# A change to a kernel

A Trainium2 kernel in raw Bass. Each change is traced through the code before it is run; then its result is given, and at the end why.

## The inputs

From the reference program:

~~~python
D_MODEL = 1024
BATCH = 1
SEQ = 512
DEPTH = 1
CHUNK = 64
N_META = 16
META_PAD = (CHUNK - N_META % CHUNK) % CHUNK
RMS_EPS = 1e-6
GLA_HEADS = 4
GLA_DK = D_MODEL // 8
GLA_DV = D_MODEL // 4
GLA_GATE_RANK = 16
GLA_GATE_NORM = 16.0
GLA_QK = GLA_HEADS * GLA_DK
GLA_VW = GLA_HEADS * GLA_DV
SSD_D_INNER = 2 * D_MODEL
SSD_HEADDIM = 64
SSD_HEADS = SSD_D_INNER // SSD_HEADDIM
SSD_GROUPS = 4
SSD_HPG = SSD_HEADS // SSD_GROUPS
SSD_STATE = 128
SSD_CONV = 4
SSD_BC = SSD_GROUPS * SSD_STATE
SSD_XBC = SSD_D_INNER + 2 * SSD_BC
PEER_HEADS = 8
PEER_N_KEYS = 128
PEER_N_EXPERTS = PEER_N_KEYS * PEER_N_KEYS
PEER_KEY_DIM = 256
PEER_HALF = PEER_KEY_DIM // 2
PEER_TOPK = 16
PEER_BLOCK = 256
IN_SPLITS = (GLA_QK, GLA_QK, GLA_VW, GLA_VW, GLA_GATE_RANK, SSD_D_INNER, SSD_XBC, SSD_HEADS, D_MODEL, D_MODEL)
IN_WIDTH = GLA_QK * 2 + GLA_VW * 2 + GLA_GATE_RANK + SSD_D_INNER + SSD_XBC + SSD_HEADS + 2 * D_MODEL
MIX_W = D_MODEL
HEAD_DIM = 64
ATTN_W = MIX_W // 2
def setup_inputs(seed=0):
    out = dict(first_inputs(seed))
    for name, value in second_inputs(seed + 1).items():
        if name != "x":
            out[name + "_2"] = value
    return out
def setup_inputs(seed=0):
    import zlib
    import numpy as np
    out = dict(_drawn_inputs(seed))
    spreads = {}
    factors = {'attn_sinks_2': 5.375,
     'mix_post_norm_2': 3.501,
     'ffn_pre_norm_2': 3.547,
     'conv_b_2': 6.953,
     'ffn_post_norm_2': 4.627}
    for name, (base, spread) in spreads.items():
        noise = np.random.default_rng([zlib.crc32(name.encode()), seed]).standard_normal(out[name].shape)
        drawn = base * np.exp(spread * noise) if base else spread * noise
        out[name] = __import__('jax').numpy.asarray(drawn.astype(out[name].dtype))
    for name, factor in factors.items():
        out[name] = (out[name] * factor).astype(out[name].dtype)
    return out
~~~

## The kernel

This version passes the check below. Parts that the changes do not touch are left out, as marked.

~~~python
from contextlib import ExitStack
import numpy as np
import concourse.bass as bass
from concourse import mybir
F32 = mybir.dt.float32
F32R = mybir.dt.float32r
U32 = mybir.dt.uint32
ALU = mybir.AluOpType
ACT = mybir.ActivationFunctionType
AX = mybir.AxisListType.X
P = 128
D = 1024
KD = D // P
SEQ = 512
META = 16
L = META + SEQ
NB = SEQ // P
CH = 64
EPS = 1e-6
RING = 4
GLA_HEADS, GLA_DK, GLA_DV, GATE_RANK = 4, 128, 256, 16
SSD_GROUPS, SSD_HPG, SSD_HD = 4, 8, 64
SSD_HEADS = SSD_GROUPS * SSD_HPG
PEER_HEADS, KEYS, TOPK = 8, 128, 16
# ... lines 25 to 32 left out
def places(widths):
    at, out = 0, {}
# ... lines 35 to 74 left out
class Core:
# ... lines 76 to 81 left out
    def sems(self, phase, names):
        self.in_use += [self.nc.alloc_semaphore(name=f"{phase}_{n}") for n in names.split()]
        return self.in_use[-len(names.split()):]
# ... lines 85 to 99 left out
def load_phase(k, name, pairs):
    (loaded,) = k.sems(name, "loaded")
# ... lines 102 to 107 left out
def store_phase(k, name, to, source):
    (stored,) = k.sems(name, "stored")
# ... lines 110 to 114 left out
def norm_phase(k, name, src, dst, weight, groups, tiles, n, add=None):
# ... lines 116 to 118 left out
    squared, square_used, summed, root, recip, scaled = k.sems(name, "squared square_used summed root recip scaled")
    with ExitStack() as ctx:
# ... lines 121 to 126 left out
        with nc.Block() as block:
# ... lines 128 to 156 left out
            def _(dve):
                nc.vector.memset(eps[:], EPS).then_inc(scaled, 1)
                done = 1
                for g in range(groups):
# ... lines 161 to 165 left out
                    for t in range(tiles):
                        m = g * tiles + t
                        if weight is None:
                            nc.vector.tensor_tensor(dst[:, m, :], src[:, m, :], rstd[:, g % 2, :],
                                                    ALU.mult).then_inc(scaled, 1)
                        else:
                            nc.vector.scalar_tensor_tensor(dst[:, m, :], src[:, m, :], weight[:, m:m + 1],
                                                           rstd[:, g % 2, :], ALU.mult, ALU.mult).then_inc(scaled, 1)
# ... lines 174 to 182 left out
def split_phase(k, name, src, pair, tiles):
    nc = k.nc
    high_done, low_done = k.sems(name, "high_done low_done")
    high, low = pair
    with nc.Block() as block:
# ... lines 188 to 192 left out
        def _(dve):
            for t in range(tiles):
                dve.wait_ge(high_done, t + 1)
                nc.vector.tensor_tensor(low[:, t, :], src[:, t, :], high[:, t, :].bitcast(F32), ALU.subtract).then_inc(low_done, 1)
def product_phase(k, name, w_dram, x, kt, mt, n, finish, dst=None, other=None, at=0, source=None, silu_from=None):
# ... lines 198 to 204 left out
    product, psum_read, gate_out, written, high_done, low_done = k.sems(
        name, "product psum_read gate_out written high_done low_done")
    x_high, x_low, x_low_pool = k.sems(name, "x_high x_low x_low_pool") if source is not None else (None,) * 3
    w_in = k.sems(name, " ".join(f"w_in{r}" for r in range(raws)))
    gated = finish in ("times_silu", "times_gate", "gate_add")
    func = {"silu": ACT.Silu, "times_silu": ACT.Silu, "times_gate": ACT.Sigmoid, "gate_add": ACT.Sigmoid}.get(finish, ACT.Copy)
    with ExitStack() as ctx:
        def sb(nm, shape, dt=F32):
            return ctx.enter_context(nc.sbuf_tensor(f"{name}_{nm}", shape, dt))
# ... lines 214 to 223 left out
        def split_source(engine, op, tiles, done):
            if source is not None:
                for t in tiles:
                    engine.wait_ge(x_high, t + 1)
                    op(x[1][:, t, :], source[:, t, :], x[0][:, t, :].bitcast(F32), ALU.subtract).then_inc(done, 1)
        with nc.Block() as block:
# ... lines 230 to 241 left out
            def _(pe):
# ... lines 243 to 246 left out
                with pe.Fori(0, mt // U) as g:
                    for r in range(U):
                        pe.wait_ge(low_done, g * U + (r + 1 + raws))
                        pe.wait_ge(psum_read, g * U + (r + 1))
                        for c in range(kt):
                            cols = slice(c * P, (c + 1) * P)
# ... lines 253 to 263 left out
            def finish_tile(dve, g, r):
# ... lines 265 to 268 left out
                elif gated:
                    dve.wait_ge(psum_read, m + (1 + per))
                    if finish == "gate_add":
                        nc.vector.tensor_tensor(temp2[:], temp[:, r % 2, :], flat(other, m), ALU.mult).then_inc(gate_out, 1)
# ... lines 273 to 275 left out
                    else:
                        nc.vector.tensor_tensor(flat(dst, m), flat(dst, m), temp[:, r % 2, :], ALU.mult).then_inc(gate_out, 1)
# ... lines 278 to 322 left out
def small_products_phase(k, name, hn, w_low, low, w_dt, dt_raw):
    nc = k.nc
    done, evicted = k.sems(name, "done evicted")
# ... lines 326 to 352 left out
def gla_phase(k, name, hn, low, gate_w, wq, wk, wv, o):
    nc = k.nc
    SC = GLA_DK ** -0.5
    (q_in, k_in, v_in, q_done, k_done, v_done, gate_done, gate_abs, gate_exp, gate_ln, lg_done, g_done, g_last, e_done, to_last,
     prod, kdt_done, att_done, kdt_ready, v_ready, kv_done, state, att_copy, att_ready, o_done, o_out, head_gate, cleared,
     high_done, low_done) = k.sems(
        name, "q_in k_in v_in q_done k_done v_done gate_done gate_abs gate_exp gate_ln lg_done g_done g_last e_done to_last prod "
              "kdt_done att_done kdt_ready v_ready kv_done state att_copy att_ready o_done o_out head_gate cleared high_done low_done")
    with ExitStack() as ctx:
        def sb(n, shape):
            return ctx.enter_context(nc.sbuf_tensor(f"{name}_{n}", shape, F32))
# ... lines 364 to 374 left out
        B = k.banks
# ... lines 376 to 379 left out
        def state_bank(c):
            if c == 0:
                return B[:, 1, 0:256]
            bank, at = 4 + 2 * ((c - 1) % 2) + (c - 1) // 4, ((c - 1) // 2 % 2) * 256
            return B[:, bank, at:at + 256]
        with nc.Block() as block:
# ... lines 386 to 398 left out
            def _(pe):
                pe.sem_inc(v_done, 1)
                pe.sem_inc(gate_done, 1)
                with pe.Fori(0, GLA_HEADS) as h:
# ... lines 403 to 408 left out
                    for i, sem in enumerate((q_done, k_done)):
# ... lines 410 to 422 left out
                    for b in range(NB + 1):
                        cols = block_cols(b) if b < NB else slice(0, P)
# ... lines 425 to 436 left out
                    for c in range(1, 9):
                        b, half = (c - 1) // 2, (c - 1) % 2
# ... lines 439 to 446 left out
                    for c in range(8):
                        b, half = (c - 1) // 2, (c - 1) % 2
                        rows = slice(0, META) if c == 0 else slice(half * CH, half * CH + CH)
# ... lines 450 to 500 left out
            def _(dve):
                nc.vector.memset(att[:], 0.0).then_inc(cleared, 1)
                dve.wait_ge(cleared, 1)
                with dve.Fori(0, GLA_HEADS) as h:
# ... lines 505 to 512 left out
                    nc.vector.scalar_tensor_tensor(lg[:], B[:, 6, :], 0.0, ab[:], ALU.min, ALU.subtract).then_inc(lg_done, 1)
# ... lines 514 to 521 left out
                    for to, bank, sc, e in ((qe, 0, SC, e_pos), (qn, 0, SC, e_neg), (kn, 2, 1.0, e_neg), (ke, 2, 1.0, e_pos),
# ... lines 523 to 525 left out
                        nc.vector.scalar_tensor_tensor(to[:].rearrange(two, h=2), B[:, bank:bank + 2, 0:264], sc,
                                                       e[:].rearrange(two, h=2), ALU.mult, ALU.mult).then_inc(prod, 1)
# ... lines 528 to 538 left out
                    for c in range(1, 8):
                        dve.wait_ge(state, h * 8 + c)
                        kv = state_bank(c)
                        nc.vector.scalar_tensor_tensor(S[:, c, :], S[:, c - 1, :], e_pos[:, META + c * CH - 1:META + c * CH],
                                                       kv, ALU.mult, ALU.add).then_inc(state, 1)
def ssd_prep_phase(k, name, dt, bias, a_log, acum, e_acum, to_end, e_total, e_total_m):
    nc = k.nc
    B = k.banks
    (biased, abs_done, u_done, v, neg, sums, diff, e_diff, exps) = k.sems(
# ... lines 548 to 550 left out
    with ExitStack() as ctx:
        def sb(nm):
            return ctx.enter_context(nc.sbuf_tensor(f"{name}_{nm}", [P, n], F32))
# ... lines 554 to 557 left out
        with nc.Block() as block:
            @block.vector
            def _(dve):
                done = [0]
                def step(ins):
                    ins.then_inc(v, 1)
                    done[0] += 1
                    dve.wait_ge(v, done[0])
# ... lines 566 to 579 left out
                nc.vector.scalar_tensor_tensor(a[:].rearrange("p (b n) -> p b n", n=SSD_HEADS), dt[:], -1.0,
                                               ea[:, 0:SSD_HEADS].unsqueeze(1).to_broadcast([P, NB + 1, SSD_HEADS]),
                                               ALU.mult, ALU.mult).then_inc(neg, 1)
# ... lines 583 to 587 left out
                nc.vector.tensor_tensor(to_end_f[:, 0:nx], B[:, 1, 0:nx], acum_f[:, 0:nx], ALU.subtract).then_inc(diff, 1)
                nc.vector.tensor_tensor(to_end_f[0:META, nx:n], B[0:META, 1, nx:n], acum_f[0:META, nx:n],
                                        ALU.subtract).then_inc(diff, 1)
# ... lines 591 to 593 left out
            def _(act):
# ... lines 595 to 602 left out
                for half in range(2):
                    nc.scalar.activation(e_total[:, half].rearrange(flat), B[:, 2 + half, 0:nx], ACT.Exp).then_inc(exps, 1)
# ... lines 605 to 617 left out
def ssd_phase(k, name, hn, w_xbc, conv, skip, dt, acum, e_acum, to_end, e_total, e_total_m, y, spare):
    nc = k.nc
    B = k.banks
    T, H, HD = 6, SSD_HPG, SSD_HD
    SIDE = {0: (0, 1), 1: (2, 3), 2: (4,)}
    LOW_AFTER = {1: (2,), 3: (3,), 4: (4, 5)}
    w_in = k.sems(name, "w_in0 w_in1 w_in2")
    (high_done, low_done, params, product, raw_out, tap, act_done, skipped, x_turned, x_used, b_turned, b_out, cb_done, diag, row_done,
     diff, absd, seg, m_ready, kv_done, decayed, state, inter_scaled, y_done, y_tok, y_turned, y_out, passed, passed_pool) = k.sems(
        name, "high_done low_done params product raw_out tap act_done skipped x_turned x_used b_turned b_out cb_done diag row_done "
              "diff absd seg m_ready kv_done decayed state inter_scaled y_done y_tok y_turned y_out passed passed_pool")
    with ExitStack() as ctx:
        def sb(n, shape):
            return ctx.enter_context(nc.sbuf_tensor(f"{name}_{n}", shape, F32))
# ... lines 632 to 649 left out
        with nc.Block() as block:
# ... lines 651 to 661 left out
            def _(pool):
# ... lines 663 to 669 left out
                with pool.Fori(0, SSD_GROUPS) as g:
# ... lines 671 to 684 left out
                    for j in range(4):
                        pool.wait_ge(act_done, g * T + j + 3)
                        pool.sem_inc(passed_pool, 1)
                        nc.gpsimd.tensor_scalar(xd[:, j, :], xc[:, 2 + j, :], dg[:, j:j + 1], None, ALU.mult).then_inc(skipped, 1)
# ... lines 689 to 691 left out
            def _(pe):
                pe.sem_inc(product, 2)
                pe.sem_inc(row_done, 2)
                with pe.Fori(0, SSD_GROUPS) as g:
                    def row_part(b):
# ... lines 697 to 701 left out
                        nc.tensor.matmul(B[r, 6 + b % 2, 0:H * n], k.const("same")[r, r] if b < NB else k.const("ones")[r, r],
                                         X[r, b % 2, 0:H * n], start=True, stop=True).then_inc(row_done, 1)
# ... lines 704 to 722 left out
                    for c in range(1, 9):
                        b, half = (c - 1) // 2, (c - 1) % 2
                        nc.tensor.matmul(B[half * CH:half * CH + CH, 3, b * CH:b * CH + CH], xc[:, 0, chunk_cols(c)],
# ... lines 726 to 738 left out
                    def state_part(c):
                        b, half = (c - 1) // 2, (c - 1) % 2
                        rr = meta if c == 0 else slice(half * CH, half * CH + CH)
# ... lines 742 to 760 left out
                    for b in range(NB + 1):
# ... lines 762 to 765 left out
                        for h in range(H):
# ... lines 767 to 785 left out
            def _(act):
                with act.Fori(0, SSD_GROUPS) as g:
# ... lines 788 to 790 left out
                    def decays(b):
                        r, n = (full, HD) if b < NB else (meta, META)
                        act.wait_ge(diff, g * 5 + b + 1)
                        nc.scalar.activation(M[r, b, 0:H * n], M[r, b, 0:H * n], ACT.Abs).then_inc(absd, 1)
                        act.wait_ge(absd, g * 5 + b + 1)
                        nc.scalar.activation(M[r, b, 0:H * n], M[r, b, 0:H * n], ACT.Exp, scale=-1.0).then_inc(seg, 1)
# ... lines 797 to 815 left out
            def _(dve):
# ... lines 817 to 824 left out
                with dve.Fori(0, SSD_GROUPS) as g:
                    def convolve(j):
# ... lines 827 to 830 left out
                        nc.vector.tensor_scalar(to, x, cw[:, j, 3:4], cw[:, j, 4:5], ALU.mult, ALU.add).then_inc(tap, 1)
                        for s in (1, 2, 3):
                            dve.wait_ge(tap, g * 24 + 4 * j + s + 1)
                            nc.vector.scalar_tensor_tensor(to[:, s:L], x[:, 0:L - s], cw[:, j, 3 - s:4 - s], to[:, s:L],
                                                           ALU.mult, ALU.add).then_inc(tap, 1)
                    def difference(b):
                        r, n = (full, HD) if b < NB else (meta, META)
                        dve.wait_ge(row_done, g * 5 + b + 3)
                        nc.vector.tensor_tensor(heads(M[r, b, 0:H * n], n), heads(B[r, 6 + b % 2, 0:H * n], n),
                                                of(acum, r, b, g, n), ALU.subtract).then_inc(diff, 1)
# ... lines 841 to 847 left out
                    for b in range(NB + 1):
# ... lines 849 to 853 left out
                        nc.vector.tensor_tensor(heads(M[r, b, 0:H * n], n), heads(M[r, b, 0:H * n], n),
                                                cb.unsqueeze(1).to_broadcast([r.stop, H, n]), ALU.mult).then_inc(m_ready, 1)
                    for b in range(NB + 1):
                        r = full if b < NB else meta
                        dve.wait_ge(x_turned, g * 5 + b + 1)
                        for to, by in ((xdt, dt), (xend, to_end)):
                            nc.vector.tensor_tensor(heads(to[r, b, :]), heads(B[r, 6 + b % 2, :]), of(by, r, b, g), ALU.mult
                                                    ).then_inc(x_used, 1)
                    def new_state(c):
                        b, half = (c - 1) // 2, (c - 1) % 2
# ... lines 864 to 868 left out
                        by = e_total[:, half, b, bass.ds(g * H, H)].unsqueeze(2).to_broadcast([P, H, HD])
                        nc.vector.tensor_tensor(heads(decay[:]), heads(S[:, (c - 1) % 4, :]), by, ALU.mult).then_inc(decayed, 1)
# ... lines 871 to 874 left out
                    def add_skip(b):
                        cols, n = (block_cols(b), P) if b < NB else (meta, META)
                        dve.wait_ge(skipped, g * 4 + 4)
                        dve.wait_ge(y_turned, g * 5 + b + 1)
                        nc.vector.tensor_tensor(y[:, bass.ds(g * 4, 4), cols], xd[:, :, cols],
                                                B[:, 4 + b % 2, 0:4 * n].rearrange("p (j n) -> p j n", j=4), ALU.add
                                                ).then_inc(y_out, 1)
                    for b in range(NB + 1):
# ... lines 883 to 887 left out
                        if b < NB:
                            nc.vector.tensor_tensor(heads(yt[r, b % 2, :]), heads(B[r, before, :]), of(e_acum, r, b, g), ALU.mult
# ... lines 890 to 895 left out
                            new_state(3 + 2 * b)
                        if b > 0:
                            add_skip(b - 1)
                        if b in (NB - 2, NB - 1):
                            split(g + 1, b - NB + 2)
                    add_skip(NB)
# ... lines 902 to 913 stand in the diff
    H, SIDES = PEER_HEADS, 2 * PEER_HEADS
    LOW = -3.0e38
    TILES = KEYS
    HALVES = 2 * NB
    GROUPS = HALF // PER
    STORES = 8
    KEYS_PART = KEYS // STORES
    (scored, scores_out, steps, passed, exp_need, exp_done, turned, chosen_out, hot_done, spread_done, copied,
     u_high, u_low, u_done, gelu, v_high, v_low, v_done, a_full, a_high, a_low, added) = k.sems(
        name, "scored scores_out steps passed exp_need exp_done turned chosen_out hot_done spread_done copied "
# ... lines 924 to 941 stand in the diff
        ah, al = sb("ah", [P, 2, SEQ], F32R), sb("al", [P, 2, SEQ], F32R)
        weights = picked[:, 2, :].rearrange("p (h n) -> p h n", h=H)
        iota, iota16 = k.const("iota"), k.const("iota16")
        def block_of(b):
            return slice(b * P, (b + 1) * P)
        with nc.Block() as program:
            @program.sync
            def _(sp):
                def store_part(half, part):
                    if part == 0:
                        sp.wait_ge(copied, (half + 1) * GROUPS)
                    r = slice(part * KEYS_PART, (part + 1) * KEYS_PART)
                    sp.dma_start(w_dram[r, :, half * HALF:(half + 1) * HALF].rearrange("i j n -> j i n"), out[:, r, :]
                                 ).then_inc(w_stored, 16)
                for t in range(TILES):
                    if t >= RING:
# ... lines 958 to 964 stand in the diff
                def others(g, r, base):
                    sp.dma_start(ws[:, r, :], w_dram[bass.ds(g * RING + r, 1)].rearrange("a p n -> (a p) n")).then_inc(ws_in[r], 16)
                    sp.dma_start(es[:, r, :], early[bass.ds(g * RING + r, 1)].rearrange("a p n -> (a p) n")).then_inc(es_in[r], 16)
                sp.wait_ge(chosen_out, NB)
                sp.wait_ge(w_stored, 16 * STORES * HALVES)
# ... lines 970 to 983 left out
            def _(pe):
                def score(b):
                    if b:
                        pe.wait_ge(scores_out, b)
                    for r in range(SIDES):
                        last = nc.tensor.matmul(B[:, 4 + r // 4, (r % 4) * KEYS:(r % 4 + 1) * KEYS], q[:, r, block_of(b)],
                                                keys[:, r, :], start=True, stop=True)
                    last.then_inc(scored, 1)
                def spread(n):
                    pe.wait_ge(hot_done, n + 1)
# ... lines 994 to 1001 stand in the diff
                    if b == 0:
                        pe.wait_ge(scores_out, NB)
                    else:
                        pe.wait_ge(chosen_out, b)
                    for j in range(3):
# ... lines 1007 to 1009 left out
                for t in range(TILES):
                    groups = spread_groups(t)
                    if groups and groups[0] % (2 * GROUPS) == 0:
                        turn(groups[0] // (2 * GROUPS))
                    pe.wait_ge(u_low, t + 1)
                    if t >= 2:
                        pe.wait_ge(gelu, t - 1)
                    for c in range(KD):
                        last = product3(nc, B[:, t % 2, :], [a[:, t % 2, c * P:(c + 1) * P] for a in (high, low)],
# ... lines 1019 to 1026 stand in the diff
                    order = range(2, KD + 2) if first else range(KD)
                    for c in order:
                        if first and c >= KD:
                            pe.wait_ge(gelu, TILES - 1 + c - KD)
                        m = c % KD
                        last = product3(nc, B[:, m, :], [a[:, t % 2, m * P:(m + 1) * P] for a in (high, low)],
                                        [a[:, t % 2, :] for a in (ah, al)], first, end)
                    last.then_inc(v_done, 1)
                pe.wait_ge(copied, HALVES * GROUPS)
# ... lines 1036 to 1049 left out
            def _(act):
                def scores_copy(b):
                    act.wait_ge(scored, b + 1)
                    nc.scalar.activation(q[:, :, block_of(b)], B[:, 4:8, :].rearrange("p a (r n) -> p (a r) n", n=KEYS), ACT.Copy
# ... lines 1054 to 1059 left out
                def copy_out(n):
                    act.wait_ge(spread_done, n + 1)
                    half = n // GROUPS
                    if n % GROUPS == 0 and half:
                        act.wait_ge(w_stored, 16 * STORES * half)
                    i = (n % GROUPS) * PER
                    nc.scalar.activation(out[:, :, i:i + PER], B[:, 2 + n % 2, :].rearrange("p (t n) -> p n t", t=PER), ACT.Copy
# ... lines 1067 to 1070 left out
                def choose(b):
                    act.wait_ge(turned, b + 1)
                    nc.scalar.activation(chosen[:, :, block_of(b)], B[:, 4, 0:3 * P].rearrange("p (a n) -> p a n", a=3), ACT.Copy
# ... lines 1074 to 1078 left out
                    nc.scalar.activation(A[:, t % 2, :], B[:, t % 2, :], ACT.Gelu_apprx_tanh).then_inc(gelu, 1)
                    act.wait_ge(gelu, t + 1)
                    act.dma_start(early[t], A[:, t % 2, :]).then_inc(a_stored[t % 2], 16)
                high_part(0)
                scores_copy(0)
                high_part(1)
# ... lines 1085 to 1093 stand in the diff
                    if t + 2 < TILES:
                        high_part(t + 2)
                    for n in groups[-1:]:
                        copy_out(n)
                    finish(t)
                    if 1 <= t + 1 < NB:
# ... lines 1100 to 1115 left out
            def _(pool):
                for t in range(TILES):
# ... lines 1118 to 1120 left out
                    nc.gpsimd.tensor_tensor(low[:, t % 2, :], raw[:, t % RING, :], high[:, t % 2, :].bitcast(F32), ALU.subtract
                                            ).then_inc(u_low, 1)
            @program.vector
            def _(dve):
                done = [0]
                def step(ins):
                    ins.then_inc(steps, 1)
                    done[0] += 1
# ... lines 1129 to 1164 stand in the diff
                                            ).then_inc(exp_need, 1)
                    pos_f = pos[:].rearrange("p h n -> p (h n)")
                    step(nc.vector.tensor_scalar(parts[:, 0, :], pos_f, 4, None, ALU.logical_shift_right))
                    step(nc.vector.tensor_scalar(parts[:, 1, :], pos_f, 15, None, ALU.bitwise_and))
                    settle()
                    step(nc.vector.tensor_copy(partsf[:], parts[:]))
                    settle()
                    for side in range(2):
                        step(nc.vector.tensor_tensor(hot, partsf[:, side, :].unsqueeze(2).to_broadcast([P, P, TOPK]),
                                                     iota16.unsqueeze(1).to_broadcast([P, P, TOPK]), ALU.is_equal))
                        settle()
                        h4 = hot.rearrange("p (h n) a -> p h n a", h=H)
                        step(nc.vector.tensor_tensor(h4, h4, idxf[:, side::2, :].unsqueeze(2).to_broadcast(square), ALU.mult))
                        settle()
                        step(nc.vector.tensor_reduce(picked[:, side, :], hot, AX, ALU.add))
                        settle()
                    dve.wait_ge(exp_done, b + 1)
                    step(nc.vector.tensor_reduce(total[:], weights, AX, ALU.add))
                    settle()
                    step(nc.vector.reciprocal(total[:], total[:]))
                    settle()
                    step(nc.vector.tensor_tensor(weights, weights, total[:].unsqueeze(2).to_broadcast([P, H, TOPK]), ALU.mult))
                    assert done[0] == SCORE_STEPS * (b + 1), done
                def one_hots(n):
                    if n >= 2:
                        dve.wait_ge(spread_done, n - 1)
                    four = slice(n * PER, (n + 1) * PER)
                    nc.vector.tensor_tensor(cols[:, n % 2], iota.unsqueeze(1).to_broadcast([P, PER, P]),
# ... lines 1193 to 1204 stand in the diff
                    dve.wait_ge(ws_in[r], g * 16 + 16)
                    dve.wait_ge(es_in[r], g * 16 + 16)
                    if first and r < 2:
                        dve.wait_ge(a_stored[r], 16 * TILES // 2)
                    else:
                        dve.wait_ge(a_low, g * RING + (r - 1))
                        dve.wait_ge(a_high, g * RING + (r - 1))
                    nc.vector.tensor_tensor(A[:, r % 2, :], es[:, r, :], ws[:, r, :], ALU.mult).then_inc(a_full, 1)
                    dve.wait_ge(v_high, g * RING + (r + 1))
                    nc.vector.tensor_tensor(low[:, r % 2, :], raw[:, r, :], high[:, r % 2, :].bitcast(F32), ALU.subtract
                                            ).then_inc(v_low, 1)
                    dve.wait_ge(a_high, g * RING + (r + 1))
                    nc.vector.tensor_tensor(al[:, r % 2, :], A[:, r % 2, :], ah[:, r % 2, :].bitcast(F32), ALU.subtract
# ... lines 1218 to 1226 left out
def keys_values_phase(k, name, x, w_dram, key, value):
    nc = k.nc
    B = k.banks
    done, out, high_done, low_done = k.sems(name, "done out high_done low_done")
    w_in = k.sems(name, "w_in0 w_in1")
    W = 2 * P
    PARTS = w_dram.shape[2] // W
    with ExitStack() as ctx:
        raw = ctx.enter_context(nc.sbuf_tensor(f"{name}_raw", [P, 2, KD, W], F32))
        w = [ctx.enter_context(nc.sbuf_tensor(f"{name}_{n}", [P, 2, KD, W], F32R)) for n in ("high", "low")]
        with nc.Block() as block:
# ... lines 1238 to 1244 left out
            def _(dve):
                for j in range(PARTS):
# ... lines 1247 to 1251 left out
                    nc.vector.tensor_tensor(w[1][:, j % 2], raw[:, j % 2], w[0][:, j % 2].bitcast(F32), ALU.subtract
# ... lines 1253 to 1269 left out
            def _(act):
                act.wait_ge(done, 1)
                nc.scalar.activation(key[:], B[:, 0, :], ACT.Copy).then_inc(out, 1)
                for j in range(PARTS):
                    act.wait_ge(done, j + 2)
                    n, at = (P, 0) if j == 0 else (W, P + (j - 1) * W)
                    for half in range(2):
                        nc.scalar.activation(value[:, 2 * half:2 * half + 2, at:at + n],
                                             B[:, 1 + 2 * j + half, 0:2 * n].rearrange("p (b n) -> p b n", b=2), ACT.Copy
                                             ).then_inc(out, 1)
def token_mixers_phase(k, name, q, key, value, sinks, out, rq, rkey, gate, rout):
    nc = k.nc
    B = k.banks
    SC, R_SC = A_HD ** -0.5, P ** -0.5
    (q_tile, scored, masked, max_done, exp_done, inv, normed, turned, turned_out, o_done, o_out, sunk) = k.sems(
        name, "q_tile scored masked max_done exp_done inv normed turned turned_out o_done o_out sunk")
    (rotated, cosd, sind, pair, outer, inner_done, att_ready, kz_turned, kz_copied, kv_done, state, v_head, ro_done, ro_out,
     mean_done, centred, squared, var_done, root, r_inv, r_normed, final) = k.sems(
# ... lines 1288 to 1292 left out
    with ExitStack() as ctx:
        def sb(n, shape):
            return ctx.enter_context(nc.sbuf_tensor(f"{name}_{n}", shape, F32))
# ... lines 1296 to 1315 left out
        with nc.Block() as program:
# ... lines 1317 to 1400 left out
            def _(dve):
                dve.sem_inc(masked, 2)
                nc.vector.memset(eps[:], EPS).then_inc(final, 1)
                with dve.Fori(0, R_HEADS) as t:
                    def scale(u):
# ... lines 1406 to 1409 left out
                        nc.vector.tensor_scalar(pr[:, u % 2, 0:n], pr[:, u % 2, 0:n], rinv[:, u:u + 1], None, ALU.mult
                                                ).then_inc(normed, 1)
                    def ret_rotate():
                        for i, (x, s) in enumerate(((rq, 1.0), (rkey, R_SC))):
                            nc.vector.scalar_tensor_tensor(tc[:, i, :], head(x, t), s, cos, ALU.mult, ALU.mult).then_inc(cosd, 1)
                        dve.wait_ge(rotated, t + 1)
                        for i, s in enumerate((1.0, R_SC)):
                            nc.vector.scalar_tensor_tensor(ts[:, i, :], B[:, 5 + i, :], s, sin, ALU.mult, ALU.mult).then_inc(sind, 1)
# ... lines 1418 to 1425 left out
                    def ret_inner():
                        dve.wait_ge(inner_done, t + 1)
                        nc.vector.tensor_tensor(att[:].rearrange(blocks, b=NB), B[:, 7, :].rearrange(blocks, b=NB),
                                                table("dintra", t), ALU.mult).then_inc(att_ready, 1)
                    def ret_states():
                        dve.wait_ge(kv_done, t + 1)
                        nc.vector.tensor_copy(S[:, 1, :], B[:, 6, 0:P]).then_inc(state, 1)
                        for b in (2, 3):
                            dve.wait_ge(state, t * 3 + b - 1)
                            decay = k.consts2[:, bass.ds(t + CONST2_AT["decay"][0], 1)]
                            nc.vector.scalar_tensor_tensor(S[:, b, :], S[:, b - 1, :], decay, B[:, 6, block(b - 1)],
                                                           ALU.mult, ALU.add).then_inc(state, 1)
                    def ret_centre():
                        dve.wait_ge(mean_done, t + 1)
                        nc.vector.scalar_tensor_tensor(cent[:], B[:, 5, :], -1.0 / P, o[:], ALU.mult, ALU.add).then_inc(centred, 1)
                    def ret_finish():
# ... lines 1442 to 1444 left out
                        nc.vector.tensor_tensor(cent[:], cent[:], std[:], ALU.mult).then_inc(r_normed, 1)
                        dve.wait_ge(r_normed, t + 1)
                        nc.vector.tensor_tensor(head(rout, t), cent[:], head(gate, t), ALU.mult).then_inc(final, 1)
                    after = {0: ret_rotate, 2: ret_inner, 4: ret_states, 6: ret_centre}
                    for u, (kv, b) in enumerate(UNITS):
# ... lines 1450 to 1454 left out
                        nc.vector.scalar_tensor_tensor(sc[:, u % 2, 1:1 + n], B[:, u % 2, 0:n], SC, band[:, 2 * P - n:2 * P],
                                                       ALU.mult, ALU.add).then_inc(masked, 1)
# ... lines 1457 to 1502 left out
def gated_conv_phase(k, name, x, source, w_dram, taps, y):
    nc = k.nc
    B = k.banks
    product, tap, gelu, y_full, y_high, y_done, high_done, low_done, x_high, x_low = k.sems(
        name, "product tap gelu y_full y_high y_done high_done low_done x_high x_low")
    w_in = k.sems(name, "w_in0 w_in1 w_in2 w_in3")
    with ExitStack() as ctx:
        def sb(n, shape, dt=F32):
            return ctx.enter_context(nc.sbuf_tensor(f"{name}_{n}", shape, dt))
# ... lines 1512 to 1514 left out
        with nc.Block() as block:
# ... lines 1516 to 1534 left out
            def _(dve):
# ... lines 1536 to 1541 left out
                with dve.Fori(0, 2 * FT // RING) as g:
                    for r in range(RING):
# ... lines 1544 to 1548 left out
                        nc.vector.tensor_scalar(to, a, weight(2), weight(3), ALU.mult, ALU.add).then_inc(tap, 1)
                        for s in (1, 2):
                            dve.wait_ge(tap, g * 3 * RING + (3 * r + s + 3 * RING))
                            nc.vector.scalar_tensor_tensor(to[:, s:SEQ], a[:, 0:SEQ - s], weight(2 - s), to[:, s:SEQ],
                                                           ALU.mult, ALU.add).then_inc(tap, 1)
                        if r % 2 == 1:
                            dve.wait_ge(gelu, g * 2 + (r // 2 + 1))
                            dve.wait_ge(tap, g * 3 * RING + (3 * r + 3 + 3 * RING))
                            nc.vector.tensor_tensor(conv[:, r, :], ge[:, r // 2, :], conv[:, r, :], ALU.mult).then_inc(y_full, 1)
                            dve.wait_ge(y_high, g * 2 + (r // 2 + 1))
                            high, low = (a[:, bass.ds(g * 2 + r // 2, 1), :].rearrange("p a n -> p (a n)") for a in y)
                            nc.vector.tensor_tensor(low, conv[:, r, :], high.bitcast(F32), ALU.subtract).then_inc(y_done, 1)
# ... lines 1561 to 1569 left out
            def _(act):
# ... lines 1571 to 1584 left out
                def turn(g, first):
                    for r in range(RING):
# ... lines 1587 to 1589 left out
                        part = high_part if r % 2 else gelu_part
# ... lines 1591 to 1599 left out
def rows(w):
# ... lines 1601 to 1648 left out
def pair_of(nc, ctx, name, tiles, n):
    return [ctx.enter_context(nc.sbuf_tensor(f"{name}_{part}", [P, tiles, n], F32R)) for part in ("high", "low")]
def first_mixer(k, d, h):
    nc = k.nc
    with ExitStack() as ctx:
        def sb(n, shape):
            return ctx.enter_context(nc.sbuf_tensor(n, shape, F32))
# ... lines 1656 to 1659 left out
        with ExitStack() as scan:
            def sb2(n, shape):
                return scan.enter_context(nc.sbuf_tensor(n, shape, F32))
# ... lines 1663 to 1667 left out
            with ExitStack() as inner:
                hn_full = inner.enter_context(nc.sbuf_tensor("hn_full", [P, KD, L], F32))
                w_low = inner.enter_context(nc.sbuf_tensor("w_low", [P, KD, GATE_RANK], F32))
# ... lines 1671 to 1686 left out
            for half in range(2):
                product_phase(k, f"ups{half}", d["w_up_ssd"], y_pair, KD, KD, SEQ, "add" if half else "copy", dst=mixed_x,
                              at=half * D, source=y_x[:, half * KD:(half + 1) * KD, :])
# ... lines 1690 to 1700 left out
def first_experts(k, d, hx):
    nc = k.nc
    with ExitStack() as ctx:
        def sb(n, shape):
            return ctx.enter_context(nc.sbuf_tensor(n, shape, F32))
# ... lines 1706 to 1721 left out
def second_block(k, d, x2):
    nc = k.nc
    with ExitStack() as ctx:
        def sb(n, shape):
            return ctx.enter_context(nc.sbuf_tensor(n, shape, F32))
# ... lines 1727 to 1729 left out
        with ExitStack() as inner:
            def sb2(n, shape):
                return inner.enter_context(nc.sbuf_tensor(n, shape, F32))
# ... lines 1733 to 1776 left out
~~~

## The check

Each version is built for the chip and then run in the instruction-level simulator with its race detector on. The run must end, and the outputs must be finite and agree with the reference within bounds. A version can fail by a data race, a semaphore race, a deadlock, NaN or inf, wrong values, a read of memory that it has not written, or a refusal by the build. The simulator fills memory that was never written with NaN and refuses most reads of bytes that still belong to an earlier tile. The race detector takes semaphore waits and drains, with what follows from them, as order. Queue order serves between TensorE's matmuls and transposes, except in the row-tile case below; on another engine it does not order a compute instruction's write after an earlier compute instruction's read, whatever the distance. It also counts as data races, when nothing orders them, two engines on one PSUM bank and 32-partition quadrant, reads included; two matmuls from different row tiles of one tiling mode into one bank and quadrant; and two Pool instructions in which different Q7 cores both read or both write the same 16 partitions, the cores being counted from each operand's start partition. A wait on an engine's compute instruction covers its earlier compute instructions. Most reads of SBUF or PSUM bytes last written under another tensor's name are refused, padding included.

## Change 1, to the kernel above

~~~diff
--- before.py
+++ after.py
@@ -902,12 +902,12 @@
 SCORE_STEPS = 5 * (2 * PEER_HEADS + PEER_HEADS) + 14
 HALF = 64
 PER = 4
-SPREAD_AT = [start + i for block in range(NB) for start in (12 + 26 * block, 22 + 26 * block) for i in range(HALF // (PER * 4))]
+SPREAD_AT = [start + i for block in range(NB) for start in (9 + 30 * block, 21 + 30 * block) for i in range(HALF // (PER * 2))]
 def spread_groups(t):
     if t not in SPREAD_AT:
         return []
     n = SPREAD_AT.index(t)
-    return [4 * n + i for i in range(4)]
+    return [2 * n + i for i in range(2)]
 def experts_phase(k, name, q, out, keys, hb, u, v, acc, early, w_dram, ws, es):
     nc = k.nc
     B = k.banks
@@ -924,18 +924,19 @@
               "u_high u_low u_done gelu v_high v_low v_done a_full a_high a_low added")
     raw_in, ws_in, es_in = (k.sems(name, " ".join(f"{n}_in{r}" for r in range(RING))) for n in ("raw", "ws", "es"))
     a_stored = k.sems(name, "a_stored0 a_stored1")
-    (w_stored,) = k.sems(name, "w_stored")
+    w_stored, w_split = k.sems(name, "w_stored w_split")
     with ExitStack() as ctx:
         def sb(n, shape, dt=F32):
             return ctx.enter_context(nc.sbuf_tensor(f"{name}_{n}", shape, dt))
         chosen = sb("chosen", [P, 3, SEQ])
         top, idx, idxf = sb("top", [P, SIDES, TOPK]), sb("idx", [P, SIDES, TOPK], U32), sb("idxf", [P, SIDES, TOPK])
-        cand, crest = sb("cand", [P, H, TOPK * TOPK]), sb("crest", [P, H, TOPK * TOPK])
+        cand = sb("cand", [P, H, TOPK * TOPK])
         best, pos = sb("best", [P, H, TOPK]), sb("pos", [P, H, TOPK], U32)
         parts, partsf = sb("parts", [P, 2, H * TOPK], U32), sb("partsf", [P, 2, H * TOPK])
-        hot = crest[:].rearrange("p h (n a) -> p (h n) a", a=TOPK)
+        hot = cand[:].rearrange("p h (n a) -> p (h n) a", a=TOPK)
         picked, total = sb("picked", [P, 3, H * TOPK]), sb("total", [P, H])
-        cols, rws = sb("cols", [P, 2, PER, P]), sb("rows", [P, 2, PER, P])
+        cols, rws = sb("cols", [P, 2, PER, P], F32R), sb("rows", [P, 2, PER, 2, P], F32R)
+        w_high, w_low = sb("w_high", [P, SEQ], F32R), sb("w_low", [P, SEQ])
         raw = sb("raw", [P, RING, KD * P])
         high, low = sb("high", [P, 2, KD * P], F32R), sb("low", [P, 2, KD * P], F32R)
         A = sb("A", [P, 2, SEQ])
@@ -958,7 +959,7 @@
                         sp.wait_ge(u_low, t - RING + 1)
                     sp.dma_start(raw[:, t % RING, :], u[t]).then_inc(raw_in[t % RING], 16)
                     for half in range(HALVES):
-                        last = SPREAD_AT[(half + 1) * GROUPS // 4 - 1]
+                        last = SPREAD_AT[(half + 1) * GROUPS // 2 - 1]
                         if last + 4 <= t < last + 8:
                             for part in (2 * (t - last - 4), 2 * (t - last - 4) + 1):
                                 store_part(half, part)
@@ -994,8 +995,9 @@
                     if n >= 2:
                         pe.wait_ge(copied, n - 1)
                     for i in range(PER):
-                        last = nc.tensor.matmul(B[:, 2 + n % 2, i * P:(i + 1) * P], cols[:, n % 2, i, :], rws[:, n % 2, i, :],
-                                                start=True, stop=True)
+                        for part in range(2):
+                            last = nc.tensor.matmul(B[:, 2 + n % 2, i * P:(i + 1) * P], cols[:, n % 2, i, :], rws[:, n % 2, i, part, :],
+                                                    start=(part == 0), stop=(part == 1))
                     last.then_inc(spread_done, 1)
                 def turn(b):
                     pe.wait_ge(steps, (b + 1) * SCORE_STEPS)
@@ -1019,8 +1021,8 @@
                                         [a[:, c, :] for a in hb], c == 0, c == KD - 1)
                         if c == KD - 1:
                             last.then_inc(u_done, 1)
-                        if groups and c % 2 == 1:
-                            spread(groups[c // 2])
+                        if groups and c % 4 == 3:
+                            spread(groups[c // 4])
                     if 1 <= t + 1 < NB:
                         score(t + 1)
                 def down(t, first, end):
@@ -1085,9 +1087,9 @@
                 for t in range(TILES):
                     groups = spread_groups(t)
                     for b in range(NB):
-                        if t == SPREAD_AT[b * 2 * GROUPS // 4] - 2:
+                        if t == SPREAD_AT[b * GROUPS] - 2:
                             softmax_exp(b)
-                        if t == SPREAD_AT[b * 2 * GROUPS // 4]:
+                        if t == SPREAD_AT[b * GROUPS]:
                             choose(b)
                     for n in groups[:-1]:
                         copy_out(n)
@@ -1129,36 +1131,35 @@
                 def settle():
                     dve.wait_ge(steps, done[0])
                     dve.sem_inc(passed, 1)
-                def sixteen(rows, values, spare_values, top_of, index_of):
+                def sixteen(rows, values, top_of, index_of):
                     for r in range(rows):
                         step(nc.vector.max(top_of(r)[:, 0:8], values(r)))
                     settle()
                     for r in range(rows):
                         step(nc.vector.max_index(index_of(r)[:, 0:8], top_of(r)[:, 0:8], values(r)))
-                    if spare_values is values:
-                        settle()
-                    for r in range(rows):
-                        step(nc.vector.match_replace(spare_values(r), top_of(r)[:, 0:8], values(r), LOW))
                     settle()
                     for r in range(rows):
-                        step(nc.vector.max(top_of(r)[:, 8:16], spare_values(r)))
+                        step(nc.vector.match_replace(values(r), top_of(r)[:, 0:8], values(r), LOW))
                     settle()
                     for r in range(rows):
-                        step(nc.vector.max_index(index_of(r)[:, 8:16], top_of(r)[:, 8:16], spare_values(r)))
+                        step(nc.vector.max(top_of(r)[:, 8:16], values(r)))
+                    settle()
+                    for r in range(rows):
+                        step(nc.vector.max_index(index_of(r)[:, 8:16], top_of(r)[:, 8:16], values(r)))
                     settle()
                 def route(b):
                     def score_rows(r):
                         return q[:, r, block_of(b)]
                     dve.wait_ge(scores_out, b + 1)
                     dve.sem_inc(passed, 1)
-                    sixteen(SIDES, score_rows, score_rows, lambda r: top[:, r, :], lambda r: idx[:, r, :])
+                    sixteen(SIDES, score_rows, lambda r: top[:, r, :], lambda r: idx[:, r, :])
                     step(nc.vector.tensor_copy(idxf[:], idx[:]))
                     square = [P, H, TOPK, TOPK]
                     step(nc.vector.tensor_tensor(cand[:].rearrange("p h (a c) -> p h a c", a=TOPK),
                                                  top[:, 0::2, :].unsqueeze(3).to_broadcast(square),
                                                  top[:, 1::2, :].unsqueeze(2).to_broadcast(square), ALU.add))
                     settle()
-                    sixteen(H, lambda r: cand[:, r, :], lambda r: crest[:, r, :], lambda r: best[:, r, :], lambda r: pos[:, r, :])
+                    sixteen(H, lambda r: cand[:, r, :], lambda r: best[:, r, :], lambda r: pos[:, r, :])
                     if b:
                         dve.wait_ge(chosen_out, b)
                     nc.vector.tensor_tensor(weights, best[:], best[:, :, 0:1].to_broadcast([P, H, TOPK]), ALU.subtract
@@ -1193,12 +1194,18 @@
                                             chosen[:, 1, four].unsqueeze(2).to_broadcast([P, PER, P]), ALU.is_equal)
                     for i in range(PER):
                         at = slice(n * PER + i, n * PER + i + 1)
-                        last = nc.vector.tensor_scalar(rws[:, n % 2, i, :], iota, chosen[:, 0, at], chosen[:, 2, at],
-                                                       ALU.is_equal, ALU.mult)
+                        for part, w in enumerate((w_high[:, at].bitcast(F32), w_low[:, at])):
+                            last = nc.vector.tensor_scalar(rws[:, n % 2, i, part, :], iota, chosen[:, 0, at], w,
+                                                           ALU.is_equal, ALU.mult)
                     last.then_inc(hot_done, 1)
                 for b in range(NB):
                     route(b)
                     dve.wait_ge(chosen_out, b + 1)
+                    nc.vector.tensor_copy(w_high[:, block_of(b)], chosen[:, 2, block_of(b)]).then_inc(w_split, 1)
+                    dve.wait_ge(w_split, 2 * b + 1)
+                    nc.vector.tensor_tensor(w_low[:, block_of(b)], chosen[:, 2, block_of(b)], w_high[:, block_of(b)].bitcast(F32),
+                                            ALU.subtract).then_inc(w_split, 1)
+                    dve.wait_ge(w_split, 2 * b + 2)
                     for n in range(b * 2 * GROUPS, (b + 1) * 2 * GROUPS):
                         one_hots(n)
                 def full_and_lows(g, r, first):
~~~

### Trace

**Step 1. Inventory.**
- Hunk 1: `SPREAD_AT` gets starts `9 + 30*block` and `21 + 30*block`, with `HALF // (PER*2)` entries each. `spread_groups` returns two groups per tile.
- Hunk 2: semaphore `w_split` is added. `crest` is removed and `hot` becomes a view of `cand`. `cols` and `rows` become F32R, and `rows` gains a dimension of 2. `w_high` (F32R) and `w_low` (F32) are new.
- Hunk 3: the index of a half's last tile is now `(half+1)*GROUPS//2 - 1`.
- Hunk 4: spread does two accumulating matmuls per column block, in PSUM banks 2 and 3.
- Hunk 5: spreads come at `c % 4 == 3`.
- Hunk 6: `softmax_exp` and `choose` are placed by `SPREAD_AT[b*GROUPS]`.
- Hunk 7: `sixteen` replaces in place, always with a settle before it.
- Hunk 8: one-hots write two row parts from the split weights; `w_split` waits are added.

**Step 2. Schedule numbers.** GROUPS = 64/4 = 16, and each start has 64/8 = 8 entries. Tiles are 9..16, 21..28, 39..46, 51..58, 69..76, 81..88, 99..106, 111..118: 64 entries, no repeats, all below 128. Position p gives groups 2p and 2p+1, so 0..127. `groups[0] % 32 == 0` holds at positions 0, 16, 32, 48 (tiles 9, 39, 69, 99), giving `turn(0..3)`. `SPREAD_AT[b * GROUPS]` names the same tiles, so `choose(b)` and `turn(b)` meet on one tile. In a tile, c=3 spreads `groups[0]` and c=7 spreads `groups[1]`. All indices agree.

**Step 3. Can the stores deadlock with the copies?** Half 0 ends at tile 16, and its stores are issued by SP at t=20..23, two parts each. Act's first copy of half 1 is at t=21 and waits `w_stored` ≥ 128. SP at t=23 first needs `u_low` ≥ 20, meaning tile 19's low part. Act issued `high_part(19)` at its t=17, and by t=21 it has issued through `high_part(22)`. The PE's tile 20 needs only `gelu` ≥ 19, from tile 18. Nothing here depends on Act passing t=21. The `copied` ≥ 16 wait of part 0 is met by tile 16. Half 2 repeats this: last tile 46, stores 50..53, next copy at 51; SP at 53 needs `u_low` ≥ 50, while high parts are issued through 52. Odd halves are looser: last 28, stores 32..35, next copy 39. The final half ends at 118 and stores at 122..125, so all 64 stores are issued and the later wait for 16·8·8 can be met. No cycle.

**Step 4. PE, Act and DVE around a spread.** At tile 9 the PE's `spread(0)` waits `hot_done` ≥ 1; DVE gives it after `choose(0)`, which follows `turn(0)`, already issued ahead of the product. For n=3 in tile 10, `copied` ≥ 2 is met by tile 9's copies. Act's `copy_out(groups[0])` waits for a matmul at c=3 that does not need tile t+2. `u_done` is attached to the last product before `spread(groups[1])`, so `high_part(t+2)` need not wait for that spread. The inner `last` in `spread` is its own local name. `softmax_exp(1)` is at tile 37, while DVE's group 31 needs `spread_done` ≥ 30, reached by tile 28. `softmax_exp(0)` at tile 7 comes after the four score copies of tiles 0..2. The waits advance in every block.

**Step 5. PSUM accumulation.** For each i, part 0 has `start=(part == 0)` and part 1 accumulates on the same 128 columns. The Trainium skill's PSUM page says a starting matmul clears bits over the whole bank but keeps data. Does that break a sum? Part 1 of block i is issued before part 0 of block i+1, so only finished columns lose their bits. The interleaved product is in bank `t % 2`, 0 or 1, never in 2 or 3. Reuse of bank 2 or 3 is held by `pe.wait_ge(copied, n - 1)`. The sums stand.

**Step 6. Operands and precision.** Both matmul operands are F32R, stationary 128 columns, moving 128, contiguous. `cols` holds 0 or 1. `w_high` is the rounded weight and `w_low` the fp32 remainder; the latter is rounded again when written to F32R `rows`. High plus low therefore recovers almost the fp32 weight, and multiplying by one or zero adds no error. Both pointer scalars of `tensor_scalar` are fp32: `chosen[:, 0, at]` and either `w_high[:, at].bitcast(F32)` or `w_low[:, at]`, each [P, 1]. The vector pages require one shared dtype, which is kept. All operands start at partition 0, so the quadrant hang does not arise. DVE writing F32R occurs already in `low`.

**Step 7. Ordering of the weight split.** `chosen[:, 2, block]` is written by Act and covered by `chosen_out` ≥ b+1. The copy raises `w_split` to 2b+1, waited before the subtraction reads `w_high`; the subtraction raises it to 2b+2, waited before the one-hots use it as scalar. For b=1 the values are 3 and 4, from 2. Only DVE increments, in order, so each wait has one meeting increment. Each block writes its own columns once, so no write follows an old read. Every column is written under its own name before use.

**Step 8. `rows` reuse.** Group n overwrites slot `n % 2` after `spread_done` ≥ n-1, hence after group n-2's eight matmuls, the increment being on the last. `hot_done` is on the eighth `tensor_scalar`, which covers the earlier ones.

**Step 9. In-place `sixteen` and the shared `cand`.** Could `match_replace` overwrite `cand` while `max_index` reads it? A settle now stands between them on every call, waiting `steps` to `done[0]`. The second `max` and second `max_index` read the replaced row, the same contents `crest` held. The first of `hot`'s writes comes after the last settle of `sixteen`. From then on the candidates in `cand` are not read again, so losing the candidates harms nothing. Side 1's `is_equal` follows side 0's reduction by a settle. In the next block the `cand` write follows many settles after the last `hot` reduction. Could any step still read the old `crest`? Every remaining line of `route` is printed and none names it.

**Step 10. Counts.** `sixteen` still makes five steps per row: 5·16 + 5·8 = 120. The others are idxf, cand, two parts, partsf, six for the sides, and three at the end: 14. The assertion and `turn`'s wait agree. The extra settle adds one `passed` increment per block; no printed line of this phase waits on `passed`, and the omitted lines cannot settle it further.

**Step 11. Space.** `crest` frees 8·256·4 = 8192 bytes. `rows` grows by 4096, and `w_high` and `w_low` take 2048 each. The change is zero.

**Step 12. Weighing.** No fault was found. The riskiest new access is `hot` overwriting `cand`, closed by the final `settle()` of `sixteen`; next is the copy at tile 21 against the stores, closed by SP's modest `u_low` ≥ 20. Remaining doubt concerns unseen waiters on `passed` and builder rules for F32R. The forecast is a pass.

Verdict before the run: it passes the check (chance of passing: 88 in 100).

### Result

The version passed the check. It also gave the right result on a Trainium2 chip.

## Why change 1 passed

A near version deadlocked:

~~~text
DeadlockException: Deadlock detected!
simulate(): machine quiescent with 5 timeline(s) still parked — deadlock:
  The program has branches, so an instruction said to be still to come may never run.
  Core 0: SP is stuck at I-5992 (EventSemaphore, just before kernel.py:967): experts_w_stored (Sem186) is 896 and must be >= 1024. Everything found on this core that adds to it has run; SP I-5971 (DMACopy, kernel.py:955) is the last in program order.
[cut]
~~~

From that version to this one:

~~~diff
--- before.py
+++ after.py
@@ -903,5 +903,5 @@
 HALF = 64
 PER = 4
-SPREAD_AT = [start + i for block in range(NB) for start in (11 + 31 * block, 24 + 31 * block) for i in range(HALF // (PER * 2))]
+SPREAD_AT = [start + i for block in range(NB) for start in (9 + 30 * block, 21 + 30 * block) for i in range(HALF // (PER * 2))]
 def spread_groups(t):
     if t not in SPREAD_AT:
~~~

The easiest place to break is the tail of the schedule. The sync loop issues a half's stores only inside `for t in range(TILES)`, under `if last + 4 <= t < last + 8`, and TILES is 128. The rule, from the code, is that a half's last spread tile plus 7 must be at most 127, or stores are skipped.

In this version the last start is 21 + 90 = 111, with eight entries, so the last tile is 118. Its stores fall at t = 122 to 125, two parts each. All 64 stores are issued, and 64 × 16 = 1024 meets `sp.wait_ge(w_stored, 16 * STORES * HALVES)`.

The near version's last start is 24 + 93 = 117, so its last tile is 124. Its window is 128 to 131, outside the loop, and none of half 7's eight stores is issued. Seven halves give 7 × 128 = 896, the value in the message against 1024, and the message adds that everything found that adds to the semaphore has run. The starts `9 + 30 * block` and `21 + 30 * block` prevent this. No run shows the near version on a chip; waiting for stores never issued would hang there too.

The trace in hindsight. The forecast was right. Step 3 decided it: "the final half ends at 118 and stores at 122..125", all 64 stores, is the point on which the near version failed.

False details, harmless:
- Step 3: "tile 20 needs only `gelu` ≥ 19". It also waits `u_low` ≥ 21; `high_part(20)` is issued at t = 18.
- Step 4: "the four score copies of tiles 0..2". `scores_copy(0)` stands before the loop.
- Step 5: "only finished columns lose their bits". The PSUM page clears the whole bank, so columns not yet started lose theirs too.

Step 12 ranked `hot` over `cand` above the tail of the stores. The pass settles, for this build and simulation, the doubts about `passed` (left-out lines) and the F32R rules.

To carry over. When a change moves a schedule inside a fixed-length loop, compute the last trip of every action derived from it, such as stores at `last + 4` to `last + 7`, and compare the number issued with the final wait's count.
